# A change to a kernel

A Trainium2 kernel in Tile for eight cores. Each change is traced through the code before it is run; then its result is given, and at the end why.

## The inputs

From the reference program:

~~~python
D_MODEL = 1024
BATCH = 1
SEQ = 256
DEPTH = 2
EPS = 1e-6
ROPE_THETA = 10000.0
BLOCK = 128
MLA_HEADS = 4
MLA_Q_RANK = 256
MLA_KV_RANK = 128
MLA_NOPE = 128
MLA_ROPE = 64
MLA_V = 128
MLA_QK = MLA_NOPE + MLA_ROPE
MLA_WIDTH = MLA_HEADS * MLA_V
SWA_HEADS = 8
SWA_KV_HEADS = 2
SWA_HEAD_DIM = 64
WINDOW = 128
SWA_WIDTH = SWA_HEADS * SWA_HEAD_DIM
MIX_WIDTH = MLA_WIDTH + SWA_WIDTH
IN_SPLITS = (MLA_Q_RANK, MLA_KV_RANK, MLA_ROPE,
             SWA_HEADS * SWA_HEAD_DIM, SWA_KV_HEADS * SWA_HEAD_DIM, SWA_KV_HEADS * SWA_HEAD_DIM)
IN_COLS = sum(IN_SPLITS)
D_FF = 2816
kernel_name = "hybrid_mla_swa_sink_macaron"
_drawn_inputs = setup_float32
def setup_float32(seed: int = 0) -> dict:
    key = jax.random.key(0)
    ks = iter(jax.random.split(key, 32))
    def w(shape, fan_in):
        return jax.random.normal(next(ks), shape, jnp.float32) * (fan_in ** -0.5)
    def gain(shape):
        return 1.0 + 0.02 * jax.random.normal(next(ks), shape, jnp.float32)
    L = DEPTH
    return {
        "x": jax.random.normal(next(ks), (BATCH, SEQ, D_MODEL), jnp.float32),
        "ffn1_norm": gain((L, D_MODEL)),
        "ffn1_w_gate": w((L, D_MODEL, D_FF), D_MODEL),
        "ffn1_w_up": w((L, D_MODEL, D_FF), D_MODEL),
        "ffn1_w_down": w((L, D_FF, D_MODEL), D_FF),
        "mix_norm": gain((L, D_MODEL)),
        "w_in": w((L, D_MODEL, IN_COLS), D_MODEL),
        "mla_q_a_norm": gain((L, MLA_Q_RANK)),
        "mla_w_q_b": w((L, MLA_Q_RANK, MLA_HEADS * MLA_QK), MLA_Q_RANK),
        "mla_kv_a_norm": gain((L, MLA_KV_RANK)),
        "mla_w_kv_b": w((L, MLA_KV_RANK, MLA_HEADS * (MLA_NOPE + MLA_V)), MLA_KV_RANK),
        "mla_q_norm": gain((L, MLA_QK)),
        "mla_k_norm": gain((L, MLA_QK)),
        "swa_q_norm": gain((L, SWA_HEAD_DIM)),
        "swa_k_norm": gain((L, SWA_HEAD_DIM)),
        "swa_sinks": 0.5 * jax.random.normal(next(ks), (L, SWA_HEADS), jnp.float32),
        "mla_out_norm": gain((L, MLA_WIDTH)),
        "swa_out_norm": gain((L, SWA_WIDTH)),
        "w_o": w((L, MIX_WIDTH, D_MODEL), MIX_WIDTH),
        "ffn2_norm": gain((L, D_MODEL)),
        "ffn2_w_gate": w((L, D_MODEL, D_FF), D_MODEL),
        "ffn2_w_up": w((L, D_MODEL, D_FF), D_MODEL),
        "ffn2_w_down": w((L, D_FF, D_MODEL), D_FF),
    }
def setup_float32(seed=0):
    import zlib
    import numpy as np
    out = dict(_drawn_inputs(seed))
    spreads = {}
    factors = {'ffn1_norm': 4.358,
     'mla_q_a_norm': 6.119,
     'mla_kv_a_norm': 3.104,
     'mla_q_norm': 6.181,
     'mla_k_norm': 6.209,
     'swa_q_norm': 6.41,
     'swa_k_norm': 6.016,
     'swa_sinks': 30.481,
     'mla_out_norm': 11.49,
     'swa_out_norm': 11.419,
     'ffn2_norm': 7.879}
    for name, (base, spread) in spreads.items():
        noise = np.random.default_rng([zlib.crc32(name.encode()), seed]).standard_normal(out[name].shape)
        drawn = base * np.exp(spread * noise) if base else spread * noise
        out[name] = __import__('jax').numpy.asarray(drawn.astype(out[name].dtype))
    for name, factor in factors.items():
        out[name] = (out[name] * factor).astype(out[name].dtype)
    return out
def setup_inputs():
    return {k: jnp.asarray(v).astype(jnp.bfloat16) for k, v in setup_float32(0).items()}
~~~

## The kernel

This version passes the check below.

~~~python
import numpy as np
import ml_dtypes
from concourse import mybir
import concourse.bass as bass
BF = mybir.dt.bfloat16
F16 = mybir.dt.float16
F32 = mybir.dt.float32
ALU = mybir.AluOpType
ACTF = mybir.ActivationFunctionType
AXX = mybir.AxisListType.X
CORES = ("core_a", "core_b", "hbm")
EPS = 1e-6
FT = (128, 128, 96)
def input_shard_spec():
    return {
        "ffn1_w_gate": (None, None, CORES),
        "ffn1_w_up": (None, None, CORES),
        "ffn1_w_down": (None, CORES, None),
        "ffn2_w_gate": (None, None, CORES),
        "ffn2_w_up": (None, None, CORES),
        "ffn2_w_down": (None, CORES, None),
        "mla_w_q_b": (None, None, ("core_a", "core_b")),
        "mla_w_kv_b": (None, None, ("core_a", "core_b")),
        "swa_sinks": (None, CORES),
    }
def _consts():
    p = np.arange(128)
    ident = np.eye(128, dtype=np.float32)
    neg = np.float32(-1e30)
    prev = np.where(p[None, :] > p[:, None], 0.0, neg)
    diag = np.where(p[None, :] <= p[:, None], 0.0, neg)
    fold = np.zeros((128, 128), np.float32)
    for i in range(64):
        for a in (i, i + 64):
            for b in (i, i + 64):
                fold[a, b] = 1.0
    blk = np.zeros((128, 128), np.float32)
    blk[:64, :64] = 1.0
    blk[64:, 64:] = 1.0
    cb = np.concatenate([ident, prev, diag, fold, blk], 1).astype(ml_dtypes.bfloat16)
    pos = np.arange(256, dtype=np.float32)
    inv = (1.0 / (np.float32(10000.0) ** (np.arange(0, 64, 2, dtype=np.float32) / 64))).astype(np.float32)
    ang = (pos[:, None] * inv[None, :]).astype(np.float32)
    cos, sin = np.cos(ang).T, np.sin(ang).T
    trig = np.concatenate([cos, cos, -sin, sin], 0).astype(np.float32)
    return cb, np.ascontiguousarray(trig)
def kernel(tc, ins, outs):
    nc = tc.nc
    out = outs[0]
    V, S, T, G = nc.vector, nc.scalar, nc.tensor, nc.gpsimd
    cb_np, trig_np = _consts()
    cb_d = nc.inline_tensor(cb_np, name="cst_bf")
    trig_d = nc.inline_tensor(trig_np, name="cst_trig")
    pid = nc.sync.partition_id()
    S.preload_act_table_set("natural_log_exp_and_others")
    with (
        tc.sbuf_pool(name="w", bufs=1) as wp,
        tc.sbuf_pool(name="wk", bufs=2) as wk,
        tc.psum_pool(name="pa", bufs=4) as pa,
        tc.psum_pool(name="pd", bufs=2) as pd,
        tc.psum_pool(name="ps", bufs=2) as ps,
    ):
        NR = 72
        rows = wp.tile([NR, 128], BF, name="rows")
        V.memset(rows[:], 0.0)
        xt = [wp.tile([128, 1024], BF, name=f"xt{b}") for b in range(2)]
        cb = wp.tile([128, 640], BF, name="cb")
        rows0 = wp.tile([8, 128], BF, name="rows0")
        nc.scalar.dma_start(out=rows0[:], in_=ins["ffn1_norm"][0].rearrange("(a p) -> a p", p=128))
        nc.sync.dma_start(out=xt[0][:], in_=ins["x"][0, 0:128, :])
        nc.scalar.dma_start(out=cb[:], in_=cb_d[:, :])
        ident, maskp, foldm, blkm = cb[:, 0:128], cb[:, 128:384], cb[:, 384:512], cb[:, 512:640]
        rows2 = wp.tile([16, 128], BF, name="rows2")
        sk = wp.tile([1, 2], BF, name="sk")
        trig = wp.tile([128, 256], F32, name="trig")
        def load_rows():
            def ld(r, n, ap, c0=0, c1=128):
                nc.sync.dma_start(out=rows[r:r + n, c0:c1], in_=ap)
            ld(0, 16, ins["ffn1_norm"][:, :].rearrange("l (a p) -> (l a) p", p=128))
            ld(16, 16, ins["mix_norm"][:, :].rearrange("l (a p) -> (l a) p", p=128))
            ld(32, 16, ins["ffn2_norm"][:, :].rearrange("l (a p) -> (l a) p", p=128))
            ld(48, 4, ins["mla_q_a_norm"][:, :].rearrange("l (a p) -> (l a) p", p=128))
            ld(52, 2, ins["mla_kv_a_norm"][:, :])
            ld(54, 2, ins["mla_q_norm"][:, 0:128])
            ld(56, 2, ins["mla_k_norm"][:, 0:128])
            for r0, nm, o in ((64, "mla_q_norm", 128), (66, "mla_k_norm", 128), (68, "swa_q_norm", 0), (70, "swa_k_norm", 0)):
                ld(r0, 2, ins[nm][:, o:o + 64], 0, 64)
            V.tensor_copy(rows[64:72, 64:96], rows[64:72, 32:64])
            V.tensor_copy(rows[64:72, 96:128], rows[64:72, 0:32])
            nc.sync.dma_start(out=trig[:], in_=trig_d[:, :])
            nc.sync.dma_start(out=rows2[:, 0:64], in_=ins["mla_out_norm"][:, :].rearrange("l (a p) -> (l a) p", p=64))
            nc.sync.dma_start(out=rows2[:, 64:128], in_=ins["swa_out_norm"][:, :].rearrange("l (a p) -> (l a) p", p=64))
            nc.sync.dma_start(out=sk[:], in_=ins["swa_sinks"][:, :].rearrange("l o -> o l"))
        xo = wp.tile([32, 1024], BF, name="xo")
        WG, WU, WD = {}, {}, {}
        pending = []
        def fetch(behind=None, us=2.6):
            while pending and us >= pending[0][0]:
                t, fn = pending.pop(0)
                us -= t
                d = fn()
                if behind is not None:
                    tc.add_manual_dep(
                        d.ins, behind.ins.name,
                        mybir.DependencyInfo(mybir.DependencyClass.Sync, mybir.DependencyReason.DATA),
                        reason="weights queue behind the exchange")
        def piece(us, out_, in_, post=None):
            def go():
                d = nc.sync.dma_start(out=out_, in_=in_)
                if post is not None:
                    post()
                return d
            pending.append((us, go))
        def load_ffn(l, w, first=False):
            nm = f"ffn{w}"
            for D, k in ((WG, "gate"), (WU, "up")):
                t = wp.tile([128, 8, 384], BF, name=f"W{k}{l}{w}", tag=f"W{k}", bufs=2)
                G.memset(t[:, :, 352:384], 0.0)
                src = ins[f"{nm}_w_{k}"][l].rearrange("(a p) f -> p a f", p=128)
                D[l, w] = t
                if first:
                    nc.sync.dma_start(out=t[:, :, 0:352], in_=src)
                    if k == "gate":
                        nc.sync.dma_start(out=xt[1][:], in_=ins["x"][0, 128:256, :])
                else:
                    for a in (0, 4):
                        piece(1.1, t[:, a:a + 4, 0:352], src[:, a:a + 4])
            t = wp.tile([128, 3, 1024], BF, name=f"Wd{l}{w}", tag="Wd", bufs=2)
            src = ins[f"{nm}_w_down"][l]
            if first:
                nc.sync.dma_start(out=t[:, 0:2, :], in_=src[0:256, :].rearrange("(a p) d -> p a d", p=128))
                nc.sync.dma_start(out=t[0:96, 2, :], in_=src[256:352, :])
            else:
                for a in range(3):
                    P = FT[a]
                    piece(0.8, t[0:P, a, :], src[128 * a:128 * a + P, :])
            WD[l, w] = t
        WIN, WQB, WKV, WO = {}, {}, {}, {}
        def load_mix(l):
            q = wp.tile([128, 2, 256], BF, name=f"WQB{l}")
            kv = wp.tile([128, 192], BF, name=f"WKV{l}")
            WQB[l], WKV[l] = q, kv
            if l == 0:
                WQB[l] = wp.tile([128, 2, 256], F32, name="WQB32")
                WKV[l] = wp.tile([128, 192], F32, name="WKV32")
            def qpost():
                G.tensor_copy(q[:, :, 192:224], q[:, :, 160:192])
                G.tensor_copy(q[:, :, 224:256], q[:, :, 128:160])
                if l == 0:
                    G.tensor_copy(WQB[l][:], q[:])
            def kvpost():
                if l == 0:
                    G.tensor_copy(WKV[l][:], kv[:])
            w = wp.tile([128, 8, 832], BF, name=f"WIN{l}", tag="WIN")
            src = ins["w_in"][l].rearrange("(a p) f -> p a f", p=128)
            def swap(o):
                def go():
                    G.tensor_copy(w[:, :, o + 64:o + 96], w[:, :, o + 32:o + 64])
                    G.tensor_copy(w[:, :, o + 96:o + 128], w[:, :, o:o + 32])
                return go
            piece(0.73, w[:, :, 448:512], src[:, :, bass.ds(pid * 64 + 448, 64)], swap(448))
            piece(0.73, w[:, :, 576:640], src[:, :, bass.ds((pid // 4) * 64 + 960, 64)], swap(576))
            piece(0.73, w[:, :, 704:768], src[:, :, 384:448], swap(704))
            for a in (0, 4):
                piece(1.2, w[:, a:a + 4, 0:384], src[:, a:a + 4, 0:384])
            piece(0.73, w[:, :, 384:448], src[:, :, bass.ds((pid // 4) * 64 + 1088, 64)])
            piece(0.55, q[:, :, 0:192], ins["mla_w_q_b"][l].rearrange("(a p) f -> p a f", p=128), qpost)
            piece(0.18, kv[:, 0:128], ins["mla_w_kv_b"][l][:, 0:128])
            piece(0.09, kv[:, 128:192], ins["mla_w_kv_b"][l][:, bass.ds((pid % 2) * 64 + 128, 64)], kvpost)
            WIN[l] = w
            o = wp.tile([128, 8, 1024], BF, name=f"WO{l}", tag="WO")
            for r in (0, 4):
                for b in (0, 1):
                    piece(1.57, o[64 * b:64 * b + 64, r:r + 4], ins["w_o"][l][512 * b:512 * b + 512, :].rearrange("(r p) d -> p r d", p=64)[:, r:r + 4])
            WO[l] = o
        load_ffn(0, 1, True)
        for h in range(2):
            nc.sync.dma_start(out=xo[16 * h:16 * h + 16, :], in_=ins["x"][0, bass.ds(pid * 16 + 128 * h, 16), :])
        load_rows()
        load_mix(0)
        load_ffn(0, 2)
        fetch(None, 10.0)
        def const(nm, dt, val=None, src=None):
            t = wp.tile([128, 128], dt, name=nm)
            if src is None:
                V.memset(t[:], val)
            else:
                V.tensor_copy(t[:], src)
            return t[:]
        ones = const("ones", BF, 1.0)
        ones16 = const("ones16", F16, 1.0)
        halves16 = const("halves16", F16, 0.5)
        ident16 = const("ident16", F16, src=ident)
        blk16 = const("blk16", F16, src=blkm)
        fold = {0: const("fold32", F32, src=foldm), 1: const("fold16", F16, src=foldm)}
        epst = wp.tile([128, 1], F32, name="epst")
        V.memset(epst[:], EPS)
        def rsq(o, i, scale=1.0, bias=None):
            if bias is None:
                S.activation(o, i, ACTF.Ln, scale=scale)
            else:
                S.activation(o, i, ACTF.Ln, scale=scale, bias=bias)
            S.activation(o, o, ACTF.Exp, scale=-0.5)
        SQ = 1.0 / 16
        SS = 256.0
        g0ps = ps.tile([128, 8], BF, name="g0ps", tag="s")
        T.transpose(g0ps[:], rows0[:], ident[0:8, 0:8])
        gc0 = wp.tile([128, 8], F32, name="gc0")
        V.tensor_copy(gc0[:], g0ps[:])
        def bc(ap, n):
            return ap.unsqueeze(2).to_broadcast([128, ap.shape[1], n])
        XT, R0 = {}, {}
        def prelude(b):
            tp = pa.tile([128, 8, 128], BF, name="tp", tag="a")
            for dt in range(8):
                T.transpose(tp[:, dt, :], xt[b][:, 128 * dt:128 * dt + 128], ident)
            X0 = wp.tile([128, 2, 8, 128], BF, name=f"XT{b}")
            xg0 = wk.tile([128, 8, 128], F32, name="xg0", tag="big", bufs=1)
            for c in (slice(0, 4), slice(4, 8)):
                V.tensor_tensor(xg0[:, c], tp[:, c], bc(gc0[:, c], 128), ALU.mult)
                S.activation(X0[:, 0, c], xg0[:, c], ACTF.Copy)
                V.tensor_tensor(X0[:, 1, c], xg0[:, c], X0[:, 0, c], ALU.subtract)
            sq = wk.tile([128, 8, 128], BF, name="sq0", tag="Y")
            S.activation(sq[:], tp[:], ACTF.Square)
            XT[b] = X0
            return sq
        def prelude_r(b, sq):
            mp = ps.tile([128, 128], F32, name="mp0", tag="s")
            for dt in range(8):
                T.matmul(mp[:], ones, sq[:, dt, :], start=(dt == 0), stop=(dt == 7))
            r0 = wp.tile([128, 128], F32, name=f"r0_{b}")
            rsq(r0[:], mp[:], 1.0 / 1024, epst[:])
            R0[b] = r0
        X = {}
        gc = wp.tile([128, NR], F32, name="gc")
        gout = wp.tile([128, 16], F32, name="gout")
        sink = wp.tile([128, 2], F32, name="sink")
        nsink = wp.tile([128, 2], F32, name="nsink")
        gqk = wp.tile([128, 2], F32, name="gqk")
        def prelude2():
            gps = ps.tile([128, NR], BF, name="gps", tag="s")
            T.transpose(gps[:], rows[:], ident[0:NR, 0:NR])
            V.tensor_copy(gc[:], gps[:])
            xop = ps.tile([128, 8, 32], BF, name="xop", tag="s")
            for dt in range(8):
                T.transpose(xop[:, dt, :], xo[:, 128 * dt:128 * dt + 128], ident[0:32, 0:32])
            for h in range(2):
                X[h] = wp.tile([128, 8, 16], F32, name=f"X0_{h}")
                V.tensor_copy(X[h][:], xop[:, :, 16 * h:16 * h + 16])
            g2ps = ps.tile([128, 16], BF, name="g2ps", tag="s")
            T.transpose(g2ps[:], rows2[:], ident[0:16, 0:16])
            V.tensor_copy(gout[:], g2ps[:])
            skp = ps.tile([128, 2], F32, name="skp", tag="s")
            T.matmul(skp[:], ones[0:1, :], sk[:], start=True, stop=True)
            V.tensor_copy(sink[:], skp[:])
            V.tensor_scalar(nsink[:], sink[:], -1.0, None, ALU.mult)
            V.scalar_tensor_tensor(gqk[:], gc[:, 54:56], 192.0 ** -0.5, gc[:, 56:58], ALU.mult, ALU.mult)
        TR, TQ = {}, {}
        def tables(l, V, hs=(0, 1)):
            if l not in TR:
                TR[l] = wp.tile([128, 2, 3, 128], F32, name=f"TR{l}", tag="TR")
                TQ[l] = wp.tile([128, 2, 2, 128], F32, name=f"TQ{l}", tag="TQ")
            tr, tq = TR[l], TQ[l]
            for h in hs:
                tg = trig[:, 128 * h:128 * h + 128]
                V.tensor_scalar(tr[:, h, 0, :], tg, gc[:, 68 + l:69 + l], 0.125, ALU.mult, ALU.mult)
                V.tensor_scalar(tr[:, h, 1, :], tg, gc[:, 70 + l:71 + l], None, ALU.mult)
                V.tensor_scalar(tr[:, h, 2, :], tg, gc[:, 66 + l:67 + l], None, ALU.mult)
                V.tensor_copy(tq[:, h, 0, :], gqk[:, l:l + 1].to_broadcast([128, 128]))
                V.tensor_scalar(tq[:, h, 1, :], tg, gc[:, 64 + l:65 + l], 192.0 ** -0.5, ALU.mult, ALU.mult)
        stages = [(l, s) for l in range(2) for s in ("f1", "mx", "f2")]
        RS, AGX = {}, {}
        for (l, s) in stages:
            for h in range(2):
                k = (l, s, h)
                RS[k] = wp.tile([128, 8, 16 if s == "mx" else 128], F32 if (l, s) == (0, "f1") else F16, name=f"RS{l}{s}{h}")
                if (l, s) == stages[-1]:
                    AGX[k] = wp.tile([128, 1024], BF, name=f"AGX{l}{s}{h}")
                elif (l, s) == stages[0]:
                    AGX[k] = wp.tile([128, 8, 2, 8, 16], F16, name=f"AGX{l}{s}{h}")
                else:
                    AGX[k] = wp.tile([128, 8, 1, 8, 16], F16, name=f"AGX{l}{s}{h}")
        shared = [t[:] for d in (RS, AGX) for t in d.values()]
        with tc.collective(replica_groups=[list(range(8))], shared_outs=shared, sems=24) as cc:
            sems = iter(cc.sems)
            def a2a(dst, src):
                sem = next(sems)
                cc.remote_dma_broadcast_einops(dst, src, remote_sem=sem, rearrange="R p S f -> S p R f")
                cc.wait_inc(sem, 16, acquire=[dst])
            def ag(dst, src, pat="R p f -> S p R f"):
                sem = next(sems)
                cc.remote_dma_broadcast_einops(dst, src, remote_sem=sem, repeat=pat)
                cc.wait_inc(sem, 16, acquire=[dst])
            def ffn_up(l, w, h, xins, rB):
                g = pa.tile([128, 384], F32, name="g", tag="a")
                u = pa.tile([128, 384], F32, name="u", tag="a")
                nq = len(xins(0))
                def up(dst, W):
                    for t in range(3):
                        for dt in range(8):
                            xs = xins(dt)
                            for j, xx in enumerate(xs):
                                T.matmul(dst[:, 128 * t:128 * t + 128], W[:, dt, 128 * t:128 * t + 128], xx,
                                         start=(dt == 0 and j == 0), stop=(dt == 7 and j == len(xs) - 1))
                        if t < 2:
                            yield (0.53 * nq, 0.0)
                yield from up(g, WG[l, w])
                yield (0.53 * nq, 0.0)
                if rB is None and (l, w) == (0, 1):
                    prelude_r(h, SQ0[h])
                    rB = R0[h][:]
                r3 = None if rB is None else rB.unsqueeze(1).to_broadcast([128, 3, 128])
                def v3(t):
                    return t[:].rearrange("p (t n) -> p t n", t=3)
                gs = wk.tile([128, 384], F32, name="gs")
                th = wk.tile([128, 384], F32, name="th")
                if rB is not None:
                    V.tensor_tensor(v3(gs), v3(g), r3, ALU.mult)
                    S.activation(th[:], gs[:], ACTF.Exp, scale=-1.0)
                else:
                    S.activation(th[:], g[:], ACTF.Exp, scale=-1.0)
                    V.tensor_scalar(gs[:], g[:], 1.0 / 16, None, ALU.mult)
                V.tensor_scalar(th[:], th[:], 1e18, None, ALU.min)
                yield from up(u, WU[l, w])
                S.activation(th[:], th[:], ACTF.Ln, bias=1.0)
                S.activation(th[:], th[:], ACTF.Exp, scale=-1.0)
                yield (0.53 * nq, 0.2)
                V.tensor_tensor(gs[:], gs[:], u[:], ALU.mult)
                if rB is not None:
                    V.tensor_tensor(v3(gs), v3(gs), r3, ALU.mult)
                    V.tensor_tensor(gs[:], gs[:], th[:], ALU.mult)
                    a = [wk.tile([128, 384], BF, name=f"ahl{j}") for j in range(2)]
                    S.activation(a[0][:], gs[:], ACTF.Copy)
                    V.tensor_tensor(a[1][:], gs[:], a[0][:], ALU.subtract)
                    yield (0.0, 2.8)
                    return a
                a = wk.tile([128, 384], F16, name="a")
                V.tensor_tensor(a[:], gs[:], th[:], ALU.mult)
                yield (0.0, 1.2)
                return [a]
            def ffn_down(l, w, h, aa):
                first = (l, w) == (0, 1)
                Y = wk.tile([128, 8, 8, 16], F32 if first else F16, name="Y1" if first else "Y", tag="big" if first else "Y", bufs=1 if first else 2)
                for half in range(2):
                    d = pd.tile([128, 4, 128], F32, name="d", tag="d")
                    for j in range(4):
                        dt = 4 * half + j
                        for t in range(3):
                            P = FT[t]
                            for q, a in enumerate(aa):
                                T.matmul(d[:, j, :], WD[l, w][0:P, t, 128 * dt:128 * dt + 128], a[0:P, 128 * t:128 * t + 128],
                                         start=(t == 0 and q == 0), stop=(t == 2 and q == len(aa) - 1))
                    ov = Y[:, :, 4 * half:4 * half + 4, :].rearrange("p s d j -> p d s j")
                    iv = d[:].rearrange("p d (s j) -> p d s j", j=16)
                    yield (0.8 * len(aa), 0.0)
                    if half == 0:
                        S.activation(ov, iv, ACTF.Copy)
                    else:
                        last = V.tensor_copy(ov, iv)
                a2a(RS[l, f"f{w}", h][:], Y[:].rearrange("p s d j -> p s (d j)"))
                fetch(last)
            def ffn_sum(l, w, h):
                r = RS[l, f"f{w}", h]
                if (l, w) == (0, 1):
                    p = wk.tile([128, 128], F32, name="psum1", bufs=1)
                    V.tensor_reduce(p[:], r[:].rearrange("p r f -> p f r"), AXX, ALU.add)
                    yield (0.0, 1.2)
                    return p
                p = ps.tile([128, 128], F32, name="sum", tag="s")
                for R in range(8):
                    T.matmul(p[:], ident16, r[:, R, :], start=(R == 0), stop=(R == 7))
                yield (0.53, 0.1)
                return p
            def resid(k, p, c, gcol):
                l, s, h = k
                pv = p[:].rearrange("p (d j) -> p d j", j=16)
                xn = wk.tile([128, 8, 16], F32, name=f"xn{h}")
                V.scalar_tensor_tensor(xn[:], pv, c, X[h][:], ALU.mult, ALU.add)
                X[h] = xn
                if gcol is None:
                    xs = wk.tile([128, 8, 16], BF, name="xs")
                    V.tensor_copy(xs[:], xn[:])
                    tp = pa.tile([16, 8, 128], BF, name="tpo", tag="a")
                    for dt in range(8):
                        T.transpose(tp[:, dt, :], xs[:, dt, :], ident)
                    ob = wk.tile([16, 8, 128], BF, name="ob", tag="Y")
                    S.activation(ob[:, 0:4, :], tp[:, 0:4, :], ACTF.Copy)
                    V.tensor_copy(ob[:, 4:8, :], tp[:, 4:8, :])
                    ag(AGX[k][:], ob[:].rearrange("p a n -> p (a n)"), "R j f -> S (R j) f")
                    nc.sync.dma_start(out=out[0, 128 * h:128 * h + 128, :], in_=AGX[k][:])
                    return
                sq = wk.tile([128, 8, 16], BF, name="sq")
                S.activation(sq[:], xn[:], ACTF.Square)
                xg = wk.tile([128, 8, 16], F32, name="xg")
                V.tensor_tensor(xg[:], xn[:], bc(gc[:, gcol:gcol + 8], 16), ALU.mult)
                yield (0.0, 0.9)
                mp = ps.tile([128, 16], F32, name="mp", tag="s")
                for dt in range(8):
                    T.matmul(mp[:], ones, sq[:, dt, :], start=(dt == 0), stop=(dt == 7))
                yield (0.2, 0.1)
                r = wk.tile([128, 16], F32, name="r")
                rsq(r[:], mp[:], 1.0 / 1024, epst[:])
                rb = r[:].unsqueeze(1).to_broadcast([128, 8, 16])
                if (l, s) == (0, "f1"):
                    V.tensor_tensor(xg[:], xg[:], rb, ALU.mult)
                    hs = wk.tile([128, 2, 8, 16], F16, name="hs2")
                    V.tensor_copy(hs[:, 0], xg[:])
                    last = V.tensor_tensor(hs[:, 1], xg[:], hs[:, 0], ALU.subtract)
                    ag(AGX[k][:].rearrange("p r q d j -> p r (q d j)"), hs[:].rearrange("p q d j -> p (q d j)"))
                else:
                    hs = wk.tile([128, 8, 16], F16, name="hs")
                    last = V.tensor_tensor(hs[:], xg[:], rb, ALU.mult)
                    ag(AGX[k][:].rearrange("p r q d j -> p r (q d j)"), hs[:].rearrange("p d j -> p (d j)"))
                fetch(last)
            KN, KR, KS, VM, VS = {}, {}, {}, {}, {}
            for l in range(2):
                D = F32 if l == 0 else F16
                KN[l] = wp.tile([128, 256], D, name=f"KN{l}")
                KR[l] = wp.tile([128, 256], D, name=f"KR{l}")
                KS[l] = wp.tile([128, 256], D, name=f"KS{l}")
                for h in range(2):
                    VM[l, h] = wp.tile([128, 64], F16, name=f"VM{l}{h}")
                    VS[l, h] = wp.tile([128, 64], F16, name=f"VS{l}{h}")
            def mix_attn(l, h):
                D = F32 if l == 0 else F16
                sx = str(l)
                xg = AGX[l, "f1", h]
                nx = 2 if l == 0 else 1
                W = WIN[l]
                hs = slice(128 * h, 128 * h + 128)
                def proj(dst, o):
                    for dt in range(8):
                        for q in range(nx):
                            T.matmul(dst, W[:, dt, o:o + 128], xg[:, :, q, dt, :], start=(dt == 0 and q == 0), stop=(dt == 7 and q == nx - 1))
                c1 = 0.53 * nx
                a0 = pa.tile([128, 384], F32, name="a0", tag="a")
                a1 = pa.tile([128, 512], F32, name="a1p", tag="a")
                for i, o in ((2, 256), (0, 0), (1, 128)):
                    proj(a0[:, 128 * i:128 * i + 128], o)
                    yield (c1, 0.0)
                sqc = wk.tile([128, 384], F16, name="sqc")
                S.activation(sqc[:], a0[:], ACTF.Square, scale=SQ)
                cq = wk.tile([128, 2, 128], D, name="cq" + sx, tag="cq")
                V.tensor_scalar(cq[:, 0, :], a0[:, 0:128], gc[:, 48 + 2 * l:49 + 2 * l], None, ALU.mult)
                V.tensor_scalar(cq[:, 1, :], a0[:, 128:256], gc[:, 49 + 2 * l:50 + 2 * l], None, ALU.mult)
                proj(a1[:, 0:128], 448)
                yield (c1, 0.0)
                s2 = ps.tile([128, 256], F32, name="s2", tag="s")
                T.matmul(s2[:, 128:256], ones16, sqc[:, 256:384], start=True, stop=True)
                for i in range(2):
                    T.matmul(s2[:, 0:128], ones16, sqc[:, 128 * i:128 * i + 128], start=(i == 0), stop=(i == 1))
                ru = wk.tile([128, 128], F32, name="ru")
                rsq(ru[:], s2[:, 128:256], SS / 128, epst[:])
                tq = wk.tile([128, 128], F32, name="tq")
                V.tensor_scalar(tq[:], s2[:, 0:128], EPS / 256, EPS * EPS / SS, ALU.mult, ALU.add)
                proj(a1[:, 128:256], 576)
                yield (c1 + 0.2, 0.0)
                ckv = wk.tile([128, 128], D, name="ckv" + sx, tag="ckv")
                V.scalar_tensor_tensor(ckv[:], a0[:, 256:384], gc[:, 52 + l:53 + l], ru[:], ALU.mult, ALU.mult)
                b0 = pa.tile([128, 448], F32, name="b0", tag="a")
                for i in range(2):
                    for k in range(2):
                        T.matmul(b0[:, 128 * i:128 * i + 128], WQB[l][:, k, 128 * i:128 * i + 128], cq[:, k, :], start=(k == 0), stop=(k == 1))
                yield (0.3 if l else 1.05, 0.0)
                sq2 = wk.tile([128, 384], F16, name="sq2")
                S.activation(sq2[:, 0:256], b0[:, 0:256], ACTF.Square, scale=SQ)
                qt = wk.tile([128, 2, 128], F32, name="qt")
                V.tensor_tensor(qt[:].rearrange("p a n -> p (a n)"), b0[:, 0:256], TQ[l][:, h].rearrange("p a n -> p (a n)"), ALU.mult)
                proj(a1[:, 256:384], 704)
                T.matmul(b0[:, 256:384], WKV[l][:, 0:128], ckv[:], start=True, stop=True)
                T.matmul(b0[:, 384:448], ckv[:], WKV[l][:, 128:192], start=True, stop=True)
                yield (c1 + (0.15 if l else 0.5), 0.0)
                sqs = wk.tile([128, 384], F16, name="sqs")
                S.activation(sqs[:], a1[:, 0:384], ACTF.Square, scale=SQ)
                S.activation(sq2[:, 256:384], b0[:, 256:384], ACTF.Square, scale=SQ)
                rp = wk.tile([128, 384], D, name="rp" + sx, tag="rp")
                V.tensor_tensor(rp[:], a1[:, 0:384], TR[l][:, h].rearrange("p a n -> p (a n)"), ALU.mult)
                s3 = ps.tile([128, 512], F32, name="s3", tag="s")
                T.matmul(s3[:, 0:128], ones16, sq2[:, 0:128], start=True, stop=False)
                T.matmul(s3[:, 0:128], halves16, sq2[:, 128:256], start=False, stop=True)
                proj(a1[:, 384:512], 384)
                yield (c1 + 0.13, 0.2)
                rq_ = wk.tile([128, 128], F32, name="rq_")
                V.scalar_tensor_tensor(rq_[:], s3[:, 0:128], 1.0 / 192, tq[:], ALU.mult, ALU.add)
                T.matmul(s3[:, 256:512], halves16, sqs[:, 0:256], start=True, stop=True)
                T.matmul(s3[:, 128:256], ones16, sq2[:, 256:384], start=True, stop=False)
                T.matmul(s3[:, 128:256], halves16, sqs[:, 256:384], start=False, stop=True)
                fo = pd.tile([128, 256], F32, name="fo", tag="d")
                T.matmul(fo[:], fold[l], rp[:, 128:384], start=True, stop=True)
                rqk = wk.tile([128, 384], F32, name="rqk")
                rsq(rq_[:], rq_[:], SS)
                S.activation(rqk[:, 0:128], s3[:, 128:256], ACTF.Ln, scale=SS / 192, bias=epst[:])
                S.activation(rqk[:, 128:384], s3[:, 256:512], ACTF.Ln, scale=SS / 64, bias=epst[:])
                S.activation(rqk[:], rqk[:], ACTF.Exp, scale=-0.5)
                S.activation(VM[l, h][:], b0[:, 384:448], ACTF.Copy)
                vt = wk.tile([64, 128], F16, name="vt")
                V.tensor_copy(vt[:], a1[0:64, 384:512])
                qf = wk.tile([128, 2, 128], D, name="qf" + sx, tag="qf")
                V.tensor_tensor(qf[:], qt[:], rq_[:].unsqueeze(1).to_broadcast([128, 2, 128]), ALU.mult)
                V.tensor_tensor(KN[l][:, hs], b0[:, 256:384], rqk[:, 0:128], ALU.mult)
                V.tensor_tensor(KR[l][:, hs], fo[:, 128:256], rqk[:, 0:128], ALU.mult)
                qsw = wk.tile([128, 128], D, name="qsw" + sx, tag="qsw")
                G.tensor_tensor(qsw[:], rp[:, 0:128], rqk[:, 128:256], ALU.mult)
                V.tensor_tensor(KS[l][:, hs], fo[:, 0:128], rqk[:, 256:384], ALU.mult)
                yield (0.4 if l else 0.8, 2.4)
                nk = 128 * (h + 1)
                sc = pa.tile([128, 2, 256], F32, name="sc", tag="a")
                T.matmul(sc[:, 0, 0:nk], qf[:, 0, :], KN[l][:, 0:nk], start=True, stop=False)
                T.matmul(sc[:, 0, 0:nk], qf[:, 1, :], KR[l][:, 0:nk], start=False, stop=False)
                T.matmul(sc[:, 0, nk - 128:nk], ident, maskp[:, 128:256], start=False, stop=True)
                T.matmul(sc[:, 1, 0:nk], qsw[:], KS[l][:, 0:nk], start=True, stop=False)
                T.matmul(sc[:, 1, 0:nk], ident, maskp[:, 256 - nk:256], start=False, stop=True)
                vtp = ps.tile([128, 64], F16, name="vtp", tag="s")
                T.transpose(vtp[:], vt[:], ident16[0:64, 0:64])
                yield (0.35 * (h + 1) if l else 0.9 * (h + 1), 0.2)
                nm = wk.tile([128, 2], F32, name="nm")
                V.tensor_reduce(nm[:], sc[:, :, 0:nk], AXX, ALU.max, negate=True)
                V.tensor_tensor(nm[:, 1:2], nm[:, 1:2], nsink[:, l:l + 1], ALU.min)
                V.tensor_copy(VS[l, h][:], vtp[:])
                p = wk.tile([128, 2, 256], F16, name="p")
                sm = wk.tile([128, 3], F32, name="sm")
                S.activation(p[:, 0, 0:nk], sc[:, 0, 0:nk], ACTF.Exp, bias=nm[:, 0:1], accum_out=sm[:, 0:1])
                S.activation(p[:, 1, 0:nk], sc[:, 1, 0:nk], ACTF.Exp, bias=nm[:, 1:2], accum_out=sm[:, 1:2])
                S.activation(sm[:, 2:3], sink[:, l:l + 1], ACTF.Exp, bias=nm[:, 1:2])
                V.tensor_tensor(sm[:, 1:2], sm[:, 1:2], sm[:, 2:3], ALU.add)
                rs = wk.tile([128, 2], F32, name="rs")
                V.reciprocal(rs[:], sm[:, 0:2])
                for i in range(2):
                    V.tensor_scalar(p[:, i, 0:nk], p[:, i, 0:nk], rs[:, i:i + 1], None, ALU.mult)
                yield (0.0, 2.5)
                pt = ps.tile([128, 2, 2, 128], F16, name="pt", tag="s")
                for i in range(2):
                    for kb in range(h + 1):
                        T.transpose(pt[:, i, kb, :], p[:, i, 128 * kb:128 * kb + 128], ident16)
                pT = wk.tile([128, 2, 2, 128], F16, name="pT")
                S.activation(pT[:, 0, 0:h + 1], pt[:, 0, 0:h + 1], ACTF.Copy)
                V.tensor_copy(pT[:, 1, 0:h + 1], pt[:, 1, 0:h + 1])
                yield (0.27 * (h + 1), 0.6)
                av = ps.tile([128, 128], F32, name="av", tag="s")
                for i, VV in ((0, VM), (1, VS)):
                    for kb in range(h + 1):
                        T.matmul(av[64 * i:64 * i + 64, :], VV[l, kb][:], pT[:, i, kb, :], start=(kb == 0), stop=(kb == h))
                o = wk.tile([128, 8, 16], F16, name="o")
                last = S.activation(o[:].rearrange("p r j -> p (r j)"), av[:], ACTF.Copy)
                a2a(RS[l, "mx", h][:], o[:])
                fetch(last, 3.2)
                yield (0.27 * (h + 1), 2.6)
            def mix_out(l, h):
                r = RS[l, "mx", h]
                sq = wk.tile([128, 8, 16], F16, name="sqo")
                S.activation(sq[:], r[:], ACTF.Square, scale=SQ)
                og = wk.tile([128, 8, 16], F32, name="og", tag="xg")
                V.tensor_tensor(og[:], r[:], bc(gout[:, 8 * l:8 * l + 8], 16), ALU.mult)
                so = ps.tile([128, 16], F32, name="so", tag="s")
                for R in range(8):
                    T.matmul(so[:], blk16, sq[:, R, :], start=(R == 0), stop=(R == 7))
                ro = wk.tile([128, 16], F32, name="ro")
                rsq(ro[:], so[:], SS / 512, epst[:])
                yield (0.3, 0.7)
                mixed = wk.tile([128, 8, 16], F16, name="mixed")
                V.tensor_tensor(mixed[:], og[:], ro[:].unsqueeze(1).to_broadcast([128, 8, 16]), ALU.mult)
                po = pd.tile([128, 128], F32, name="po", tag="d")
                for dt in range(8):
                    for R in range(8):
                        T.matmul(po[:, 16 * dt:16 * dt + 16], WO[l][:, R, 128 * dt:128 * dt + 128], mixed[:, R, :], start=(R == 0), stop=(R == 7))
                    if dt == 3:
                        yield (1.0, 0.3)
                yield (1.0, 0.2)
                return po
            def ffn_in(l, w, h):
                if (l, w) == (0, 1):
                    return (lambda dt: [XT[h][:, 0, dt, :], XT[h][:, 1, dt, :]]), None
                t = AGX[(l, "mx", h) if w == 2 else (l - 1, "f2", h)]
                return (lambda dt: [t[:, :, 0, dt, :]]), None
            SQ0 = {}
            def chain(h):
                SQ0[h] = prelude(h)
                yield (0.9, 2.0)
                if h == 1:
                    prelude2()
                    tables(0, G)
                for l in range(2):
                    xin, rB = ffn_in(l, 1, h)
                    a = yield from ffn_up(l, 1, h, xin, rB)
                    yield from ffn_down(l, 1, h, a)
                    if (l, h) == (0, 1):
                        load_ffn(1, 1)
                    yield (0.0, 4.0) if l == 0 else (0.0, 3.2)
                    p = yield from ffn_sum(l, 1, h)
                    yield from resid((l, "f1", h), p, 0.5 if l == 0 else 8.0, 16 + 8 * l)
                    yield (0.0, 4.0 if l == 0 else 3.2)
                    yield from mix_attn(l, h)
                    p = yield from mix_out(l, h)
                    yield from resid((l, "mx", h), p, 1.0, 32 + 8 * l)
                    if (l, h) == (0, 1):
                        load_mix(1)
                    yield (0.0, 3.2)
                    xin, rB = ffn_in(l, 2, h)
                    a = yield from ffn_up(l, 2, h, xin, rB)
                    if l == 0 and h == 1:
                        tables(1, V, (0,))
                    yield from ffn_down(l, 2, h, a)
                    if l == 0 and h == 1:
                        load_ffn(1, 2)
                        tables(1, V, (1,))
                    yield (0.0, 3.2)
                    p = yield from ffn_sum(l, 2, h)
                    yield from resid((l, "f2", h), p, 8.0, 8 if l == 0 else None)
                    yield (0.0, 3.2)
            gens, ready, pe = [chain(0), chain(1)], [0.0, 0.5], 0.0
            live = [True, True]
            E = mybir.EngineType
            with tc.manual_schedule(engines={E.PE, E.DVE, E.Activation}):
                while any(live):
                    h = min((i for i in range(2) if live[i]), key=lambda i: ready[i])
                    try:
                        c = next(gens[h])
                    except StopIteration:
                        live[h] = False
                        continue
                    if c[0]:
                        pe = max(pe, ready[h]) + c[0]
                        ready[h] = pe + c[1]
                    else:
                        ready[h] += c[1]
~~~

## The check

Each version is built for the chip and then run in the instruction-level simulator with its race detector on. The run must end, and the outputs must be finite and agree with the reference within bounds. A version can fail by a data race, a semaphore race, a deadlock, NaN or inf, wrong values, a read of memory that it has not written, or a refusal by the build. The simulator fills memory that was never written with NaN and refuses most reads of bytes that still belong to an earlier tile. Tile gives a tile its slot at its first write; tiles of one tag take their slots in the order in which the code first writes them, while other ready work may be reordered; a deadlock over slots is found when the kernel is built. The race detector takes semaphore waits and drains, with what follows from them, as order. Queue order serves between TensorE's matmuls and transposes, except in the row-tile case below; on another engine it does not order a compute instruction's write after an earlier compute instruction's read, whatever the distance. It also counts as data races, when nothing orders them, two engines on one PSUM bank and 32-partition quadrant, reads included; two matmuls from different row tiles of one tiling mode into one bank and quadrant; and two Pool instructions in which different Q7 cores both read or both write the same 16 partitions, the cores being counted from each operand's start partition. A wait on an engine's compute instruction covers its earlier compute instructions. Most reads of SBUF or PSUM bytes last written under another tensor's name are refused, padding included.

## Change 1, to the kernel above

~~~diff
--- before.py
+++ after.py
@@ -68,7 +68,7 @@
         rows0 = wp.tile([8, 128], BF, name="rows0")
         nc.scalar.dma_start(out=rows0[:], in_=ins["ffn1_norm"][0].rearrange("(a p) -> a p", p=128))
         nc.sync.dma_start(out=xt[0][:], in_=ins["x"][0, 0:128, :])
-        nc.scalar.dma_start(out=cb[:], in_=cb_d[:, :])
+        nc.sync.dma_start(out=cb[:, 0:128], in_=cb_d[:, 0:128])
         ident, maskp, foldm, blkm = cb[:, 0:128], cb[:, 128:384], cb[:, 384:512], cb[:, 512:640]
         rows2 = wp.tile([16, 128], BF, name="rows2")
         sk = wp.tile([1, 2], BF, name="sk")
@@ -96,7 +96,7 @@
         pending = []
         def fetch(behind=None, us=2.6):
             while pending and us >= pending[0][0]:
-                t, fn = pending.pop(0)
+                t, fn, _ = pending.pop(0)
                 us -= t
                 d = fn()
                 if behind is not None:
@@ -104,13 +104,16 @@
                         d.ins, behind.ins.name,
                         mybir.DependencyInfo(mybir.DependencyClass.Sync, mybir.DependencyReason.DATA),
                         reason="weights queue behind the exchange")
-        def piece(us, out_, in_, post=None):
+        def need(key):
+            while any(p[2] == key for p in pending):
+                fetch(None, pending[0][0])
+        def piece(key, us, out_, in_, post=None):
             def go():
                 d = nc.sync.dma_start(out=out_, in_=in_)
                 if post is not None:
                     post()
                 return d
-            pending.append((us, go))
+            pending.append((us, go, key))
         def load_ffn(l, w, first=False):
             nm = f"ffn{w}"
             for D, k in ((WG, "gate"), (WU, "up")):
@@ -122,9 +125,10 @@
                     nc.sync.dma_start(out=t[:, :, 0:352], in_=src)
                     if k == "gate":
                         nc.sync.dma_start(out=xt[1][:], in_=ins["x"][0, 128:256, :])
+                        nc.sync.dma_start(out=cb[:, 128:640], in_=cb_d[:, 128:640])
                 else:
                     for a in (0, 4):
-                        piece(1.1, t[:, a:a + 4, 0:352], src[:, a:a + 4])
+                        piece((l, w), 1.1, t[:, a:a + 4, 0:352], src[:, a:a + 4])
             t = wp.tile([128, 3, 1024], BF, name=f"Wd{l}{w}", tag="Wd", bufs=2)
             src = ins[f"{nm}_w_down"][l]
             if first:
@@ -133,7 +137,7 @@
             else:
                 for a in range(3):
                     P = FT[a]
-                    piece(0.8, t[0:P, a, :], src[128 * a:128 * a + P, :])
+                    piece((l, w), 0.8, t[0:P, a, :], src[128 * a:128 * a + P, :])
             WD[l, w] = t
         WIN, WQB, WKV, WO = {}, {}, {}, {}
         def load_mix(l):
@@ -158,20 +162,20 @@
                     G.tensor_copy(w[:, :, o + 64:o + 96], w[:, :, o + 32:o + 64])
                     G.tensor_copy(w[:, :, o + 96:o + 128], w[:, :, o:o + 32])
                 return go
-            piece(0.73, w[:, :, 448:512], src[:, :, bass.ds(pid * 64 + 448, 64)], swap(448))
-            piece(0.73, w[:, :, 576:640], src[:, :, bass.ds((pid // 4) * 64 + 960, 64)], swap(576))
-            piece(0.73, w[:, :, 704:768], src[:, :, 384:448], swap(704))
+            piece((l, 'm'), 0.73, w[:, :, 448:512], src[:, :, bass.ds(pid * 64 + 448, 64)], swap(448))
+            piece((l, 'm'), 0.73, w[:, :, 576:640], src[:, :, bass.ds((pid // 4) * 64 + 960, 64)], swap(576))
+            piece((l, 'm'), 0.73, w[:, :, 704:768], src[:, :, 384:448], swap(704))
             for a in (0, 4):
-                piece(1.2, w[:, a:a + 4, 0:384], src[:, a:a + 4, 0:384])
-            piece(0.73, w[:, :, 384:448], src[:, :, bass.ds((pid // 4) * 64 + 1088, 64)])
-            piece(0.55, q[:, :, 0:192], ins["mla_w_q_b"][l].rearrange("(a p) f -> p a f", p=128), qpost)
-            piece(0.18, kv[:, 0:128], ins["mla_w_kv_b"][l][:, 0:128])
-            piece(0.09, kv[:, 128:192], ins["mla_w_kv_b"][l][:, bass.ds((pid % 2) * 64 + 128, 64)], kvpost)
+                piece((l, 'm'), 1.2, w[:, a:a + 4, 0:384], src[:, a:a + 4, 0:384])
+            piece((l, 'm'), 0.73, w[:, :, 384:448], src[:, :, bass.ds((pid // 4) * 64 + 1088, 64)])
+            piece((l, 'm'), 0.55, q[:, :, 0:192], ins["mla_w_q_b"][l].rearrange("(a p) f -> p a f", p=128), qpost)
+            piece((l, 'm'), 0.18, kv[:, 0:128], ins["mla_w_kv_b"][l][:, 0:128])
+            piece((l, 'm'), 0.09, kv[:, 128:192], ins["mla_w_kv_b"][l][:, bass.ds((pid % 2) * 64 + 128, 64)], kvpost)
             WIN[l] = w
             o = wp.tile([128, 8, 1024], BF, name=f"WO{l}", tag="WO")
             for r in (0, 4):
                 for b in (0, 1):
-                    piece(1.57, o[64 * b:64 * b + 64, r:r + 4], ins["w_o"][l][512 * b:512 * b + 512, :].rearrange("(r p) d -> p r d", p=64)[:, r:r + 4])
+                    piece((l, 'o'), 1.57, o[64 * b:64 * b + 64, r:r + 4], ins["w_o"][l][512 * b:512 * b + 512, :].rearrange("(r p) d -> p r d", p=64)[:, r:r + 4])
             WO[l] = o
         load_ffn(0, 1, True)
         for h in range(2):
@@ -190,9 +194,6 @@
         ones = const("ones", BF, 1.0)
         ones16 = const("ones16", F16, 1.0)
         halves16 = const("halves16", F16, 0.5)
-        ident16 = const("ident16", F16, src=ident)
-        blk16 = const("blk16", F16, src=blkm)
-        fold = {0: const("fold32", F32, src=foldm), 1: const("fold16", F16, src=foldm)}
         epst = wp.tile([128, 1], F32, name="epst")
         V.memset(epst[:], EPS)
         def rsq(o, i, scale=1.0, bias=None):
@@ -203,6 +204,9 @@
             S.activation(o, o, ACTF.Exp, scale=-0.5)
         SQ = 1.0 / 16
         SS = 256.0
+        warm = ps.tile([128, 128], F32, name="warm", tag="s")
+        for _ in range(34):
+            T.matmul(warm[:], ones, ones, start=True, stop=True)
         g0ps = ps.tile([128, 8], BF, name="g0ps", tag="s")
         T.transpose(g0ps[:], rows0[:], ident[0:8, 0:8])
         gc0 = wp.tile([128, 8], F32, name="gc0")
@@ -237,7 +241,12 @@
         sink = wp.tile([128, 2], F32, name="sink")
         nsink = wp.tile([128, 2], F32, name="nsink")
         gqk = wp.tile([128, 2], F32, name="gqk")
+        ident16 = wp.tile([128, 128], F16, name="ident16")[:]
+        blk16 = wp.tile([128, 128], F16, name="blk16")[:]
+        fold = {0: wp.tile([128, 128], F32, name="fold32")[:], 1: wp.tile([128, 128], F16, name="fold16")[:]}
         def prelude2():
+            for t, c in ((ident16, ident), (blk16, blkm), (fold[0], foldm), (fold[1], foldm)):
+                V.tensor_copy(t, c)
             gps = ps.tile([128, NR], BF, name="gps", tag="s")
             T.transpose(gps[:], rows[:], ident[0:NR, 0:NR])
             V.tensor_copy(gc[:], gps[:])
@@ -292,6 +301,8 @@
                 cc.remote_dma_broadcast_einops(dst, src, remote_sem=sem, repeat=pat)
                 cc.wait_inc(sem, 16, acquire=[dst])
             def ffn_up(l, w, h, xins, rB):
+                if (l, w) != (0, 1):
+                    need((l, w))
                 g = pa.tile([128, 384], F32, name="g", tag="a")
                 u = pa.tile([128, 384], F32, name="u", tag="a")
                 nq = len(xins(0))
@@ -433,6 +444,7 @@
                         for q in range(nx):
                             T.matmul(dst, W[:, dt, o:o + 128], xg[:, :, q, dt, :], start=(dt == 0 and q == 0), stop=(dt == 7 and q == nx - 1))
                 c1 = 0.53 * nx
+                need((l, "m"))
                 a0 = pa.tile([128, 384], F32, name="a0", tag="a")
                 a1 = pa.tile([128, 512], F32, name="a1p", tag="a")
                 for i, o in ((2, 256), (0, 0), (1, 128)):
@@ -546,6 +558,7 @@
                 fetch(last, 3.2)
                 yield (0.27 * (h + 1), 2.6)
             def mix_out(l, h):
+                need((l, "o"))
                 r = RS[l, "mx", h]
                 sq = wk.tile([128, 8, 16], F16, name="sqo")
                 S.activation(sq[:], r[:], ACTF.Square, scale=SQ)
@@ -576,13 +589,13 @@
             def chain(h):
                 SQ0[h] = prelude(h)
                 yield (0.9, 2.0)
-                if h == 1:
-                    prelude2()
-                    tables(0, G)
                 for l in range(2):
                     xin, rB = ffn_in(l, 1, h)
                     a = yield from ffn_up(l, 1, h, xin, rB)
                     yield from ffn_down(l, 1, h, a)
+                    if (l, h) == (0, 0):
+                        prelude2()
+                        tables(0, G)
                     if (l, h) == (0, 1):
                         load_ffn(1, 1)
                     yield (0.0, 4.0) if l == 0 else (0.0, 3.2)
@@ -607,12 +620,12 @@
                     p = yield from ffn_sum(l, 2, h)
                     yield from resid((l, "f2", h), p, 8.0, 8 if l == 0 else None)
                     yield (0.0, 3.2)
-            gens, ready, pe = [chain(0), chain(1)], [0.0, 0.5], 0.0
+            gens, ready, pe = [chain(0), chain(1)], [0.0, 3.0], 0.0
             live = [True, True]
             E = mybir.EngineType
             with tc.manual_schedule(engines={E.PE, E.DVE, E.Activation}):
                 while any(live):
-                    h = min((i for i in range(2) if live[i]), key=lambda i: ready[i])
+                    h = min((i for i in range(2) if live[i]), key=lambda i: (max(ready[i], pe), i))
                     try:
                         c = next(gens[h])
                     except StopIteration:
~~~

### Trace

1. Hunks in order.
 - The `cb` load moves from the scalar queue to sync, columns 0:128 first.
 - `pending` entries gain a key; `need` is new, and every `piece` call takes a key.
 - `cb[:, 128:640]` loads after `xt[1]`.
 - The `ident16`, `blk16` and `fold` copies leave the preamble. Their tiles stay in `wp` and are filled in `prelude2`.
 - `warm` takes a slot of PSUM tag "s" for 34 matmuls.
 - `need` is called in `ffn_up`, `mix_attn` and `mix_out`.
 - `prelude2` and `tables(0, G)` move from the start of chain 1 to after chain 0's first `ffn_down`.
 - Chain 1 starts at 3.0, and the chooser uses `(max(ready[i], pe), i)`.

2. `cb`. Columns 0:128 and 128:640 are disjoint and cover all 640. Both are plain bf16 DMAs on sync. `ident` is 0:128, read by the `g0ps` transpose and `prelude`. `maskp`, `foldm` and `blkm` lie in 128:640, and that DMA is emitted inside `load_ffn(0, 1, True)`, ahead of every reader. Tile makes the readers wait on the writing DMA; closed.

3. Does `need` terminate, and do all tuples match? `pending.append((us, go, key))` and `t, fn, _ = pending.pop(0)` agree. `fetch(None, pending[0][0])` passes exactly the head's cost, so `us >= pending[0][0]` holds, one entry leaves, and `us` becomes 0.0. The loop shrinks the list every trip. All pieces in `load_ffn` and `load_mix` carry the key as first argument.

4. `need` cannot create an entry that `load_*` has not queued. If chain 0 reaches level 1 before chain 1 calls `load_ffn(1, 1)`, `load_mix(1)` or `tables(1, ...)`, a lookup such as `WG[l, w]` fails. The new chooser favours chain 0 on ties, so the order must be run by hand.

5. First trips, `ready=[0,3]`, `pe=0`. Chain 0's prelude gives pe 0.9, ready0 2.9. At 2.9 < 3.0 chain 0 starts `ffn_up`, cost 1.06 a step: 3.96, 5.02, 6.08, 7.14, 8.20, then 9.26 with ready0 9.46. Ties go to 0. Chain 1 is now at 9.26 and runs its prelude: pe 10.16, ready1 12.16. Chain 0 finishes `a` (ready0 12.26), chain 1 takes one step (13.22), then chain 0 does both halves of `ffn_down` (14.82, 16.42), then `a2a`, `prelude2` and `tables`, ready0 20.42.

6. Tag "big" has one slot, shared by `xg0` and `Y1`. If chain 1's `xg0` came between the two halves of chain 0's `Y1`, DVE would wait on a release that needs a later DVE copy. By step 5 chain 1's prelude runs before either half. Chain 1's `Y1` starts after chain 0's `a2a` is emitted. Its own half 1 then sits while chain 0 runs `mix_attn(0, 0)` from pe 27.92 to 37.22, but that code takes no "big" tile. No cycle.

7. Moved reads. `ident16`, `blk16` and `fold` are first read in `mix_attn`, `mix_out` and the later `ffn_sum`; the (0,1) sum uses `V.tensor_reduce`. `gc` and `X[h]` are first read in `resid`, chain 0 at about 21.7 and chain 1 at about 37.2. All follow `prelude2`, emitted at 16.42. `TR[0]` and `TQ[0]` are written by `tables(0, G)` in the same segment and first read in `mix_attn(0, 0)`. The tiles keep their names, and `V.tensor_copy(t, c)` fills all 128 columns. Operands are SBUF for Pool, as rule 3 of the Trainium skill's PSUM page requires.

8. At 37.22 chain 1 issues its `a2a` and at once emits the `ffn_sum` reduce, because ready1 is only 31.92. DVE then waits for the exchange. Does the exchange need later DVE work? `last = V.tensor_copy(ov, iv)` precedes the reduce, and the send needs only `Y`. A stall, no cycle.

9. Middle trips. Chain 1 starts `mix_attn(0, 1)` at 41.52; chain 0 sends its mx exchange near 46, and starts `ffn_up(0, 2)` at 59.06. Pieces of (0,2) are then gone: 2+2 weight pieces and 3 down pieces went out in chain 1's two fetches and chain 0's 3.2 fetch. `load_ffn(1, 1)` was called at 37.22. Chain 0 reaches `ffn_up(1, 1)` at 73.75, so `WG[1, 1]` exists. `load_mix(1)` ran at about 71.65. `tables(1, V, (0,))` runs at about 83.1, `load_ffn(1, 2)` and `(1,)` at about 85.2, and chain 0 enters `mix_attn(1, 0)` at 88.97. Every name is present. From there `need` drains any leftover before the readers are emitted, so step 4's question is closed by this count.

10. Single-slot tags `WIN`, `WO`, `TR`, `TQ`. Level 1 writes are emitted after both chains' level 0 readers: `load_mix(1)` follows `mix_out(0, 1)`, and chain 0's `mix_out(0, 0)` was at about 50. W tags with two slots: the (1,1) memset follows chain 1's `ffn_up(0, 1)`, and (1,2) follows `ffn_down(0, 2, 1)`, both after chain 0. The releases depend only on earlier instructions.

11. PSUM slots under the new interleaving. Tag "s" (2): a chain keeps at most one across a yield, among `sum`, `mp`, `s3`, `vtp`, `pt`; each is read out before that chain takes the next. `s2`, `so`, `av` and the `prelude2` tiles are read out within one segment. Tag "a" (4): `g`+`u`, or `a0`+`a1`, or `a1`+`b0` after `ckv`, so two per chain. Tag "d" (2): one `d`, `fo` or `po` per chain. When chain 1 holds `d` through chain 0's long run, `fo` is taken only after chain 1's copy at 37.22. Capacity suffices.

12. `warm`. `ones` is memset before the loop; bf16 operands of 128 columns, fp32 output of 512 bytes, one bank. All 34 matmuls have `start=True`, so each overwrites; TensorE queue order serves between them, on one full-array tile. Nothing reads `warm`, and its slot's next users begin with a start or a transpose. Those accumulate on nothing stale, since per the Trainium skill's PSUM page `first_mm` clears the bits over the bank.

13. Cross-chain attention: chain 1's `sc` reads `KN`, `KR`, `KS`, `VM`, `VS` of half 0. Chain 0 wrote level 0 near 38 while chain 1's `sc` is at 55.86; at level 1 chain 0 starts earlier and wins ties. Semaphores: 6 exchanges per (l, h) make 24, equal to `sems=24`, each used once, in one order on all cores.

14. Weighing: arithmetic is unchanged, and no unordered access, missing writer or slot cycle was found. The riskiest new access is chain 0's read of `TQ[1]` and `WIN[1]`, created by chain 1; it is closed by `tables(1, V, (0,))` and `load_mix(1)` being emitted at about 83 and 72, before 88.97. The forecast is a pass, with remaining doubt on a slot cycle in the late interleaving that was run only in outline.

Verdict before the run: it passes the check (chance of passing: 88 in 100).

### Result

The version passed the check.

## Why change 1 passed

A near version read memory that it had not written, or went out of bounds:

~~~text
concourse.bass_interp.WorkerFailure: Worker process crashed during simulation: 1 (exit code 1), 2 (exit code 1), 3 (exit code 1), 4 (exit code 1), 5 (exit code 1), 6 (exit code 1), 7 (exit code 1), 8 (exit code 1)
Worker 1 raised RuntimeError: Attempt to read data for sbuf tensor Wd12_1768 (id: 202) accessed memory that's potentially conflicting with
- Wd02_165 (line 129, id: 26)
(The other workers' errors are in this exception's `raised`, and on stderr.)
~~~

From that version to this one (the hunks that bear on the fault; 4 others are left out):

~~~diff
--- before.py
+++ after.py
@@ -97,5 +97,5 @@
         def fetch(behind=None, us=2.6):
             while pending and us >= pending[0][0]:
-                t, fn = pending.pop(0)
+                t, fn, _ = pending.pop(0)
                 us -= t
                 d = fn()
@@ -105,5 +105,8 @@
                         mybir.DependencyInfo(mybir.DependencyClass.Sync, mybir.DependencyReason.DATA),
                         reason="weights queue behind the exchange")
-        def piece(us, out_, in_, post=None):
+        def need(key):
+            while any(p[2] == key for p in pending):
+                fetch(None, pending[0][0])
+        def piece(key, us, out_, in_, post=None):
             def go():
                 d = nc.sync.dma_start(out=out_, in_=in_)
@@ -111,5 +114,5 @@
                     post()
                 return d
-            pending.append((us, go))
+            pending.append((us, go, key))
         def load_ffn(l, w, first=False):
             nm = f"ffn{w}"
@@ -135,5 +138,5 @@
                 for a in range(3):
                     P = FT[a]
-                    piece(0.8, t[0:P, a, :], src[128 * a:128 * a + P, :])
+                    piece((l, w), 0.8, t[0:P, a, :], src[128 * a:128 * a + P, :])
             WD[l, w] = t
         WIN, WQB, WKV, WO = {}, {}, {}, {}
@@ -299,4 +302,6 @@
                 cc.wait_inc(sem, 16, acquire=[dst])
             def ffn_up(l, w, h, xins, rB):
+                if (l, w) != (0, 1):
+                    need((l, w))
                 g = pa.tile([128, 384], F32, name="g", tag="a")
                 u = pa.tile([128, 384], F32, name="u", tag="a")
~~~

The weak place is the queue of delayed weight loads. `ffn_down` reads `WD[l, w]`, but the loads leave `pending` only when some `fetch` has budget. In the passing kernel no line tied a load to its reader; only the old chain order, with its spread of fetches, got them out in time.

The new order breaks that in the near version. Recounted by hand, two fetches find `pending` empty just before `load_mix(1)`: chain 0's after (0, "f2") and chain 1's after (0, "mx"). When chain 0 enters `ffn_up(1, 2)` at 111.31, the gate and up pieces are out, but all three 0.8 pieces of `Wd12` are still pending. Chain 1's next fetch comes only with its attention exchange, so chain 0's `ffn_down`, ready at 115.89 and run at 116.08, reads a tile not yet written. The message agrees: a read of `Wd12` meets `Wd02`, which shares tag `Wd` with `bufs=2`.

Here `need((l, w))` at the head of `ffn_up` pops entries until none carries the key. `piece((l, w), 0.8, ...)` gives the down weights that key too, so their DMAs precede the matmuls whatever the fetches did, and Tile can order them. In the order run this guard finds nothing left to pop. `need((l, "o"))` in `mix_out(1, 0)`, printed in Change 1, has already popped the last `WO1` piece at 103.41, outside any fetch's budget, so the next three fetches take every (1, 2) piece, those of `Wd12` at 108.54, before 111.31. The deciding rule, from the check's text, is that most reads of SBUF or PSUM bytes last written under another tensor's name are refused.

On a chip. No chip run of this version is shown, and a pass in the simulator leaves that open.

The trace in hindsight. The forecast was right. Step 9 decided it: "`need` drains any leftover before the readers are emitted", resting on step 3's count that `need` ends. But the trace never counted the leftover; without `need` it is three pieces, 2.4 in all, of `Wd12`. Step 14 put the greatest risk in `TQ[1]` and `WIN[1]`, while the near run failed on `Wd12`. The code corrects three details, none of which changes the verdict. In step 13, `sc` reads only `KN`, `KR` and `KS`; `VM` and `VS` are read by the `av` matmuls, and chain 0 writes its level 0 `VS` at 42.58, not near 38. In step 11, `pt` is read out before its segment's yield. In step 7, `gc` is first read in `prelude2` and `tables(0, G)`, after its write there, not in `resid`. The recount confirms 27.92, 37.22, 73.75 and 88.97 in the order run. The pass settles the doubt about a slot cycle late in the interleaving, for the build. No step rested on left-out lines; the late order was run only in outline.

To carry over. When a change reorders chains that share a budgeted queue of delayed loads, count which loads are still pending at each reader, or find the line that forces them out before it.
